# A change to a kernel

A Trainium2 kernel in raw Bass. Each change is traced through the code before it is run; then its result is given, and at the end why.

## The inputs

From the reference program:

~~~python
D_MODEL = 1024
BATCH = 1
SEQ = 256
DEPTH = 1
HEAD_DIM = 64
SCALE = HEAD_DIM ** -0.5
NSA_HEADS = 8
NSA_GROUPS = 2
NSA_HPG = NSA_HEADS // NSA_GROUPS
CMP_LEN = 32
CMP_STRIDE = 16
CMP_HIDDEN = 128
SEL_BLOCK = 64
SEL_TOPN = 8
WINDOW = 256
WIN_QBLOCK = 128
MOBA_HEADS = 4
MOBA_BLOCK = 256
MOBA_TOPK = 3
MEM_LEN = 256
MEM_HEADS = 4
GATHER_QCHUNK = 32
N_BRANCHES = 3
D_FF = -(-8 * D_MODEL // (3 * 256)) * 256
REL_BUCKETS = 32
REL_MAX_DIST = 128
N_BIAS_HEADS = NSA_HEADS + MOBA_HEADS
RMS_EPS = 1e-6
NEG_INF = -1e30
FORCE_SCORE = 1e4
NSA_Q_W = NSA_HEADS * HEAD_DIM
NSA_KV_W = NSA_GROUPS * HEAD_DIM
NSA_GATE_W = NSA_HEADS * 3
MOBA_W = MOBA_HEADS * HEAD_DIM
MEM_W = MEM_HEADS * HEAD_DIM
SPLIT_SIZES = (NSA_Q_W,) + (NSA_KV_W,) * 6 + (NSA_GATE_W,) + (MOBA_W,) * 3 + (MEM_W,) + (D_MODEL,) * N_BRANCHES
IN_WIDTH = sum(SPLIT_SIZES)
kernel_name = 'hybrid_nsa_moba_memory_block'
_drawn_inputs = setup_inputs
def setup_inputs(seed: int = 0) -> dict:
    key = jax.random.key(seed)
    ks = jax.random.split(key, 24)
    def nrm(k, shape, scale):
        return jax.random.normal(k, shape, jnp.float32) * scale
    def gain(k):
        return 1.0 + 0.05 * jax.random.normal(k, (DEPTH, D_MODEL), jnp.float32)
    return {
        'x': nrm(ks[0], (BATCH, SEQ, D_MODEL), 1.0),
        'mem': nrm(ks[1], (BATCH, MEM_LEN, D_MODEL), 1.0),
        'rel_bias': nrm(ks[2], (REL_BUCKETS, N_BIAS_HEADS), 0.1),
        'pre_mix_g': gain(ks[3]),
        'mem_norm_g': gain(ks[4]),
        'post_mix_g': gain(ks[5]),
        'w_in': nrm(ks[6], (DEPTH, D_MODEL, IN_WIDTH), D_MODEL ** -0.5),
        'cmp_pos_k': nrm(ks[7], (DEPTH, CMP_LEN, HEAD_DIM), 0.02),
        'cmp_w1_k': nrm(ks[8], (DEPTH, CMP_LEN * HEAD_DIM, CMP_HIDDEN), (CMP_LEN * HEAD_DIM) ** -0.5),
        'cmp_w2_k': nrm(ks[9], (DEPTH, CMP_HIDDEN, HEAD_DIM), CMP_HIDDEN ** -0.5),
        'cmp_pos_v': nrm(ks[10], (DEPTH, CMP_LEN, HEAD_DIM), 0.02),
        'cmp_w1_v': nrm(ks[11], (DEPTH, CMP_LEN * HEAD_DIM, CMP_HIDDEN), (CMP_LEN * HEAD_DIM) ** -0.5),
        'cmp_w2_v': nrm(ks[12], (DEPTH, CMP_HIDDEN, HEAD_DIM), CMP_HIDDEN ** -0.5),
        'w_mem_kv': nrm(ks[13], (DEPTH, D_MODEL, 2 * MEM_W), D_MODEL ** -0.5),
        'w_nsa_o': nrm(ks[14], (DEPTH, NSA_Q_W, D_MODEL), NSA_Q_W ** -0.5),
        'w_moba_o': nrm(ks[15], (DEPTH, MOBA_W, D_MODEL), MOBA_W ** -0.5),
        'w_mem_o': nrm(ks[16], (DEPTH, MEM_W, D_MODEL), MEM_W ** -0.5),
        'w_mix_out': nrm(ks[17], (DEPTH, D_MODEL, D_MODEL), D_MODEL ** -0.5),
        'pre_ffn_g': gain(ks[18]),
        'post_ffn_g': gain(ks[19]),
        'w_ffn_gate': nrm(ks[20], (DEPTH, D_MODEL, D_FF), D_MODEL ** -0.5),
        'w_ffn_up': nrm(ks[21], (DEPTH, D_MODEL, D_FF), D_MODEL ** -0.5),
        'w_ffn_down': nrm(ks[22], (DEPTH, D_FF, D_MODEL), D_FF ** -0.5),
    }
def setup_inputs(seed=0):
    import zlib
    import numpy as np
    out = dict(_drawn_inputs(seed))
    spreads = {}
    factors = {'mem_norm_g': 2.885, 'cmp_pos_k': 64.0, 'cmp_pos_v': 14.984, 'rel_bias': 3.505}
    for name, (base, spread) in spreads.items():
        noise = np.random.default_rng([zlib.crc32(name.encode()), seed]).standard_normal(out[name].shape)
        drawn = base * np.exp(spread * noise) if base else spread * noise
        out[name] = __import__('jax').numpy.asarray(drawn.astype(out[name].dtype))
    for name, factor in factors.items():
        out[name] = (out[name] * factor).astype(out[name].dtype)
    return out
~~~

## The kernel

This version passes the check below. Parts that the changes do not touch are left out, as marked.

~~~python
from contextlib import ExitStack
import concourse.bass as bass
from concourse import mybir
F32 = mybir.dt.float32
F32R = mybir.dt.float32r
ALU = mybir.AluOpType
ACT = mybir.ActivationFunctionType
AX = mybir.AxisListType.X
P = 128
SEQ = 256
TILES = SEQ // P
D = 1024
KD = D // P
HD = 64
SCALE = HD ** -0.5
NSA_H, GROUPS, HPG = 8, 2, 4
MOBA_H, MEM_H = 4, 4
BIAS_H = NSA_H + MOBA_H
CMP_LEN, CMP_STRIDE, CMP_HID = 32, 16, 128
NCMP = (SEQ - CMP_LEN) // CMP_STRIDE + 1
PAIRS = CMP_LEN // 2
# ... lines 22 to 26 left out
C_Q, C_KC, C_VC, C_KS, C_VS, C_KW, C_VW, C_GN = 0, 512, 640, 768, 896, 1024, 1152, 1280
C_QM, C_KM, C_VM, C_QX, C_GATES = 1304, 1560, 1816, 2072, 2328
ATT_W = C_GATES
SLICE = 512
ATT_TAIL = ATT_W - 4 * SLICE
RAW, SUBS = 4, 4
# ... lines 33 to 35 left out
U_GU, U_DOWN = 32, 54
UNITS = U_DOWN + 2 * KF // 4
V_GATE, V_MOBA, V_GATE_MEM, V_MEM, V_NSA, V_MIX, V_GU, V_DOWN = 24, 40, 42, 50, 52, 56, 2 * U_GU, 2 * U_DOWN
# ... lines 39 to 49 stand in the diff
        jobs.append(("moba", m, Q_MOBA + m, K_MOBA + m, NSA_H + m))
    for m in range(MEM_H):
        jobs.append(("mem", m, Q_MEM + m, K_MEM + m, None))
    for h in range(NSA_H):
        for kind, first in (("sel", K_SEL), ("win", K_WIN)):
# ... lines 55 to 65 left out
def build_layer(nc, a, out, g_scratch):
# ... lines 67 to 69 left out
    gxt, memt = a["gx"], a["memt"].rearrange("(k p) n -> p k n", p=P)
# ... lines 71 to 73 left out
    w_in, w_memkv = rows("w_in"), rows("w_mem_kv")
    w_nsa, w_moba, w_mem, w_mix = rows("w_nsa_o"), rows("w_moba_o"), rows("w_mem_o"), rows("w_mix_out")
    w_gate, w_up, w_down = rows("w_ffn_gate"), rows("w_ffn_up"), rows("w_ffn_down")
    with ExitStack() as ctx:
        def sb(name, shape, dt=F32, stack=ctx):
            return stack.enter_context(nc.sbuf_tensor(name, shape, dt))
        def psum(name, shape):
            return ctx.enter_context(nc.psum_tensor(name, shape, F32))
        def sem(name):
            return ctx.enter_context(nc.semaphore(name))
        raw = sb("raw", [P, RAW, 4, SLICE])
        wh = sb("wh", [P, SUBS, 2, SLICE], F32R)
        wl = sb("wl", [P, SUBS, 2, SLICE], F32R)
        xh = sb("xh", [P, KD, SEQ], F32R)
        with ExitStack() as early:
            gx = sb("gx", [P, G_ROOM + KD * SEQ], F32, early)
# ... lines 90 to 102 stand in the diff
                memt0 = sb("memt0", [P, KD, SEQ], F32, early)
            meml = sb("meml", [P, KD, SEQ], F32R, s)
            mems = sb("mems", [P, TILES, D], F32, s)
        gates = sb("gates", [P, TILES, 3 * D])
        with ExitStack() as s:
            w1 = sb("w1", [P, 2, PAIRS, CMP_HID], F32, s)
# ... lines 109 to 111 left out
        with ExitStack() as s:
# ... lines 113 to 122 left out
            with ExitStack() as early:
                rel = sb("rel", [BUCKETS, BIAS_H], F32, early)
# ... lines 125 to 138 stand in the diff
            w2v = sb("w2v", [CMP_HID, HD], F32, s)
            ckeys = sb("ckeys", [P, GROUPS, 2, 16], F32R, s)
# ... lines 141 to 154 left out
        acc = psum("acc", [P, 2, TILES, 512])
        sbank = psum("sbank", [P, 2, 512])
        ptb = psum("ptb", [P, 512])
        ob = psum("ob", [P, 512])
        quad = [sbank[:, 0], sbank[:, 1], ptb[:], ob[:]]
        loaded = [sem(f"loaded{i}") for i in range(RAW)]
        hi_done = sem("hi_done")
        lo_done = sem("lo_done")
        mm_done = sem("mm_done")
# ... lines 164 to 172 stand in the diff
        zeroed = sem("zeroed")
        dve_c = sem("dve_c")
        ssq_done, root_done, rstd_done = sem("ssq_done"), sem("root_done"), sem("rstd_done")
        tp_done, th_done, tl_done = sem("tp_done"), sem("th_done"), sem("tl_done")
        eps_set, bias_row = sem("eps_set"), sem("bias_row")
# ... lines 178 to 184 stand in the diff
        oh_done, ol_done = sem("oh_done"), sem("ol_done")
        silu_done, prod_done, at_done, ah_done, al_done = (sem("silu_done"), sem("prod_done"), sem("at_done"),
                                                           sem("ah_done"), sem("al_done"))
        y_done, m_done = sem("y_done"), sem("m_done")
        x1_done, fin_done = [sem("x1_done0"), sem("x1_done1")], [sem("fin_done0"), sem("fin_done1")]
        sq_done, sum_done, scaled = sem("sq_done"), sem("sum_done"), sem("scaled")
# ... lines 191 to 199 left out
        def stacked(beta, side):
            kind, first, step, second = QK_BATCHES[beta]
            h0 = first + second * side
            return slice(h0, h0 + step + 1, step)
# ... lines 204 to 209 stand in the diff
            return (dst.rearrange("p (i g d) -> p g i d", g=GROUPS, i=HPG),
                    src.rearrange("p (g i d) -> p g i d", g=GROUPS, i=HPG))
        @block.sync
        def _(sp):
# ... lines 214 to 220 stand in the diff
                    sp.dma_start(dst, src).then_inc(loaded[slot], 32 // len(parts))
            def plain(u, src, k0, c0, w=SLICE):
                unit(u, u % RAW, [(raw[:, u % RAW, :, 0:w], src[:, k0:k0 + 4, c0:c0 + w])])
            def x_columns(k0, k1):
# ... lines 225 to 234 stand in the diff
            def projection(b):
# ... lines 236 to 289 left out
        def _(pool):
            nc.gpsimd.dma_start(rel[:], a["rel_bias"]).then_inc(biasd, 16)
            nc.gpsimd.dma_start(onehot[:], a["onehot"]).then_inc(biasd, 16)
            nc.gpsimd.dma_start(const0[:], a["const0"]).then_inc(constd, 16)
            nc.gpsimd.dma_start(post[:], a["post"]).then_inc(posd, 16)
            nc.gpsimd.memset(klo[:].bitcast(F32), 0.0).then_inc(zeroed, 1)
# ... lines 296 to 322 stand in the diff
            for t, seen in ((0, 7), (1, NCMP)):
                src = tb[:, 0:NSA_H, 96 + P * t:97 + P * t]
# ... lines 325 to 345 left out
            def residual(t):
# ... lines 347 to 351 left out
                nc.gpsimd.tensor_tensor(xs[:, t, SLICE:D], xs[:, t, SLICE:D], y, ALU.add).then_inc(x1_done[1], 1)
            pool.wait_ge(xsd, 16)
            for t in range(TILES):
                residual(t)
# ... lines 356 to 364 stand in the diff
                act.wait_ge(loaded[slot], first_load)
                if not (isinstance(v, int) and v < SUBS):
# ... lines 367 to 375 stand in the diff
                    u = v // 2
                    hi(v, u % RAW, v % 2, width(v), 32 * (u // RAW + 1))
                    split[0] += 1
# ... lines 379 to 383 left out
            def round_hi(r, j):
                act.wait_ge(tp_done, 4 * (r - 2) + j + 1)
                bank = quad[j]
                if r == 3:
                    t, k0 = j // 2, 4 * (j % 2)
# ... lines 389 to 394 left out
                for kk in range(2):
                    k = 2 * j + kk
# ... lines 397 to 418 stand in the diff
            act.wait_ge(xd, 16)
            act.wait_ge(eps_set, 1)
# ... lines 421 to 423 left out
            def evac_cols(b):
# ... lines 425 to 428 left out
                if b == B_MEMKV:
                    dst, i, w = kvm[:, 0, :], 0, SLICE
                else:
                    w, c = width(v_last), pat_col(SLICE * min(b, B_MEMKV))
                    dst, i = pat[:, 0, c:c + w], 1
                src = acc[:, b % 2, 0, 0:w]
                if b == B_ATT:
                    dst, src = pair_queries(dst, src)
                nc.scalar.activation(dst, src, ACT.Copy, scale=rstd[:, i, 0:1]).then_inc(ev[0], 1)
            def high_qk(beta):
                act.wait_ge(qk_pe, beta + 1)
                bank = qk_bank(beta)
                for side in range(2):
                    heads = stacked(beta, side)
                    if QK_BATCHES[beta][0] == "q":
                        ins = nc.scalar.activation(qst[half_rows(side), heads, :], bank[half_rows(side)], ACT.Copy)
                    else:
                        for dst_side in range(2):
# ... lines 447 to 457 stand in the diff
            for k in range(4):
# ... lines 459 to 474 left out
            act.wait_ge(ev[1], B_ATT + 3)
# ... lines 476 to 488 stand in the diff
                    act.wait_ge(ev[t], b)
# ... lines 490 to 503 left out
            for n in range(JOBS + 2):
# ... lines 505 to 508 left out
                if n < JOBS:
                    kind = jobs[n][0]
                    act.wait_ge(x_done, n + 1)
                    src = sbank if kind == "mem" else sx
# ... lines 513 to 607 left out
        @block.vector
# ... lines 609 to 621 stand in the diff
                    lo(v, v // 2 % RAW, v % 2, width(v))
                    split[0] += 1
            chain = [0]
            def link(ins):
                chain[0] += 1
                ins.then_inc(dve_c, 1)
                dve.wait_ge(dve_c, chain[0])
# ... lines 629 to 633 left out
            def round_lo(r, j):
                dve.wait_ge(th_done, 4 * (r - 2) + j + 1)
                bank = quad[j]
                if r == 3:
                    t, k0 = j // 2, 4 * (j % 2)
                    for kk in range(4):
                        k = k0 + kk
                        ins = nc.vector.scalar_tensor_tensor(xl[:, k, P * t:P * t + P], bank[:, P * kk:P * kk + P],
# ... lines 642 to 645 left out
                for kk in range(2):
                    k = 2 * j + kk
                    ins = nc.vector.scalar_tensor_tensor(xl[:, k, :], bank[:, 256 * kk:256 * kk + 256], 0.5,
                                                         xh[:, k, :].bitcast(F32), ALU.mult, ALU.subtract)
                ins.then_inc(tl_done, 1)
            def x_lo(k):
                dve.wait_ge(xh_done, k + 1)
                nc.vector.scalar_tensor_tensor(xl[:, k], xt0[:, k], gcol[:, KD + k:KD + k + 1], xh[:, k].bitcast(F32),
                                               ALU.mult, ALU.subtract).then_inc(xl_done, 1)
            def mem_lo(k):
                dve.wait_ge(memh_done, k + 1)
                nc.vector.scalar_tensor_tensor(meml[:, k], memt0[:, k], gcol[:, k:k + 1], memh[:, k].bitcast(F32),
                                               ALU.mult, ALU.subtract).then_inc(meml_done, 1)
# ... lines 659 to 672 stand in the diff
            nc.vector.memset(grow[:, 0:MASK_W], MASKED / SCALE)
            nc.vector.memset(grow[:, MASK_W + SEQ:G_W], 0.0).then_inc(grow_done, 1)
            def squares_of(i, src, t):
                nc.vector.tensor_tensor_reduce(out=src[:, t], in0=src[:, t], in1=src[:, t], scale=1.0, scalar=0.0, op0=ALU.mult,
                                               op1=ALU.add, accum_out=ssq[:, i, t:t + 1]).then_inc(ssq_done, 1)
# ... lines 678 to 684 left out
            def evac_cols(b):
# ... lines 686 to 688 left out
                if b == B_MEMKV:
                    dst, i, w = kvm[:, 1, :], 0, SLICE
                else:
                    w, c = width(v_last), pat_col(SLICE * min(b, B_MEMKV))
                    dst, i = pat[:, 1, c:c + w], 1
                src = acc[:, b % 2, 1, 0:w]
                if b == B_ATT:
# ... lines 696 to 707 stand in the diff
                    heads = stacked(beta, side)
                    if QK_BATCHES[beta][0] == "q":
                        high, dst = qst[rows, heads, :], qst[half_rows(1 - side), heads, :]
                    else:
                        high, dst = khh[rows, heads, :], klo[rows, heads, :]
                    ins = nc.vector.tensor_tensor(dst, bank[rows], high.bitcast(F32), ALU.subtract)
                ins.then_inc(qk_ev[beta % 2], 1)
            evac_cols(0)
            evac_cols(1)
# ... lines 717 to 730 stand in the diff
            evac_cols(3)
            lo_to(19)
# ... lines 733 to 738 left out
            low_qk(5)
            dve.wait_ge(cmp_act, 1)
# ... lines 741 to 750 stand in the diff
            dve.wait_ge(cmp_act, 2)
            link(nc.vector.scalar_tensor_tensor(hx[:, 2, :], hx[:, 2, :], 1.0, hx[:, 0, :], ALU.add, ALU.mult))
            nc.vector.tensor_scalar(hidk[:], hx[:, 2, 0:2 * NCMP], 0.5, None, ALU.mult)
            dve.wait_ge(zeroed, 4)
            for i in range(HPG):
                ins = nc.vector.tensor_scalar(hidv[:, :, i, 0:NCMP],
                                              hx[:, 2, 2 * NCMP:4 * NCMP].rearrange("p (g c) -> p g c", g=GROUPS),
# ... lines 758 to 764 stand in the diff
                link(nc.vector.tensor_copy(ckeys[half_rows(g), g, 0, 0:NCMP], keys))
                nc.vector.tensor_tensor(ckeys[half_rows(g), g, 1, 0:NCMP], keys, ckeys[half_rows(g), g, 0, 0:NCMP].bitcast(F32),
                                        ALU.subtract)
            dve.wait_ge(zeroed, 5)
# ... lines 769 to 771 left out
            ins.then_inc(cmp_dve, 1)
            low_qk(6)
            evac_cols(5)
# ... lines 775 to 781 stand in the diff
                for g, bank in enumerate((ob, ptb)):
                    hs = slice(HPG * g, HPG * g + HPG)
                    products = bank[:, 0:2 * P].rearrange("p (t h a c) -> p a t h c", t=2, h=HPG, a=2)
                    ins = nc.vector.tensor_tensor(xc[:, :, hs, 0:NCMP], products[:, half, :, :, 0:NCMP],
# ... lines 786 to 807 left out
            for n in range(JOBS + 2):
# ... lines 809 to 842 left out
                if n == CMP_SLOT - 2:
# ... lines 844 to 848 left out
                    for t in range(TILES):
                        f8 = cst[:, 3, NSA_H * t:NSA_H * t + NSA_H]
                        ins = nc.vector.scalar_tensor_tensor(
# ... lines 852 to 946 left out
        def _(pe):
            def product(bank, h, l, k, t, slot, s, w, first, last):
                c = slice(P * t, P * t + P)
                nc.tensor.matmul(bank[:, 0:w], h[:, k, c], wh[:, slot, s, 0:w], start=first, stop=False)
# ... lines 951 to 957 stand in the diff
                                      first and s == 0, last and s == 1)
                    if t == 0 and last:
                        ins.then_inc(acc0_done, 1)
                ins.then_inc(mm_done, 1)
            def free_acc(b):
                if b < 2:
# ... lines 964 to 994 stand in the diff
                            ins = product(acc[:, b % 2, t], h, l, k0 + 2 * i + s, t, v % SUBS, s, SLICE,
                                          first and i == 0 and s == 0, i == subs - 1 and s == 1)
                        if t == 1:
                            ins.then_inc(mm_done, 1)
# ... lines 999 to 1002 left out
            def transpose_bank(r, j, src):
                bank = quad[j]
                if r == 3:
                    t, k0 = j // 2, 4 * (j % 2)
# ... lines 1007 to 1010 left out
                for kk in range(2):
                    for t in range(TILES):
                        ins = nc.tensor.transpose(bank[:, 256 * kk + P * t:256 * kk + P * t + P],
                                                  src[:, t, P * (2 * j + kk):P * (2 * j + kk) + P], ident)
                ins.then_inc(tp_done, 1)
# ... lines 1016 to 1023 stand in the diff
                for t in range(TILES):
                    pe.wait_ge(ev[t], blocks_ready)
                if beta >= 2:
# ... lines 1027 to 1053 stand in the diff
                                           start=True, stop=True)
                ins.then_inc(cmp_pe, 1)
            def logits(dst, q, t, high, low):
                cols = slice(P * t, P * t + P)
# ... lines 1058 to 1082 stand in the diff
            def scores(n):
                kind, _h, q, k, _bh = jobs[n]
                if n == 0:
                    pe.wait_ge(qk_ev[1], 3)
                    pe.wait_ge(qk_ev[0], 4)
# ... lines 1088 to 1093 left out
            def turn(n):
                kind = jobs[n][0]
                pe.wait_ge(p_done, n + 1)
# ... lines 1097 to 1103 stand in the diff
                ins.then_inc(t_done, 1)
            def values(n):
# ... lines 1106 to 1112 left out
                dst = ob[HD * (h % 2):HD * (h % 2) + HD]
# ... lines 1114 to 1128 left out
                nc.tensor.matmul(dst[:, c0:256], v[1], pts[:, n % 2, 256:512 - c0], start=False, stop=ends).then_inc(pv_done, 1)
            for n in range(JOBS + 2):
# ... lines 1131 to 1137 stand in the diff
                            ins = nc.tensor.transpose(ptb[:, 256 * g + P * t:256 * g + P * t + P],
                                                      pcz[:, t, g].rearrange("p i c -> p (i c)"), ident)
# ... lines 1140 to 1224 left out
NAMES = ["x", "mem", "rel_bias", "pre_mix_g", "mem_norm_g", "post_mix_g", "w_in", "cmp_pos_k", "cmp_w1_k", "cmp_w2_k",
         "cmp_pos_v", "cmp_w1_v", "cmp_w2_v", "w_mem_kv", "w_nsa_o", "w_moba_o", "w_mem_o", "w_mix_out",
         "pre_ffn_g", "post_ffn_g", "w_ffn_gate", "w_ffn_up", "w_ffn_down"]
def kernel(**inputs):
# ... lines 1229 to 1232 left out
    arrays = {f"in_{n}": np.ascontiguousarray(inputs[n]) for n in NAMES}
# ... lines 1234 to 1246 stand in the diff
    build_layer(nc, a, out, g_scratch)
    r = run_bass_kernel_spmd(nc, [arrays], core_ids=[0])
    return r.results[0]["out_0"]
~~~

## The check

Each version is built for the chip and then run in the instruction-level simulator with its race detector on. The run must end, and the outputs must be finite and agree with the reference within bounds. A version can fail by a data race, a semaphore race, a deadlock, NaN or inf, wrong values, a read of memory that it has not written, or a refusal by the build. The simulator fills memory that was never written with NaN and refuses most reads of bytes that still belong to an earlier tile.

## Change 1, to the kernel above

~~~diff
--- before.py
+++ after.py
@@ -39,11 +39,13 @@
 JOBS = 24
 Q_NSA, Q_MOBA, Q_MEM, Q_HEADS = 0, 8, 12, 16
 K_MEM, K_SEL, K_WIN, K_MOBA, K_HEADS = 0, 4, 6, 8, 12
-QK_BATCHES = [("q", Q_NSA, 1, 4), ("q", Q_NSA + 2, 1, 4), ("compress", 0, 0, 0), ("k", K_SEL, 2, 1),
+QK_BATCHES = [("compress", 0, 0, 0), ("q", Q_NSA, 1, 4), ("q", Q_NSA + 2, 1, 4), ("k", K_SEL, 2, 1),
               ("q", Q_MOBA, 2, 1), ("k", K_MOBA, 2, 1), ("k", K_MEM, 2, 1), ("q", Q_MEM, 2, 1)]
-QK_COMPRESS, QK_LAST = 2, 7
+QK_COMPRESS, QK_LAST = 0, 7
 G_W, MASK_W = 384, 127
-G_ROOM = 32
+G_ROOM = 64
+PIECES = 8
+CMP_W, CMP_ZERO, CMP_POS = 32, 30, 31
 def job_plan():
     jobs = []
     for m in range(MOBA_H):
@@ -90,13 +92,14 @@
         sb("gains", [P, G_ROOM])
         xl = sb("xl", [P, KD, SEQ], F32R)
         gcol, xt0 = gx[:, 0:3 * KD], gx[:, G_ROOM:].rearrange("p (k n) -> p k n", k=KD)
-        const0 = sb("const0", [P, P + TILES])
+        const0 = sb("const0", [P, P + TILES + GROUPS * NCMP])
+        add_groups = const0[:, P + TILES:]
         ident, row_any = const0[:, 0:P], const0[:, P:P + TILES]
         eps = sb("eps", [P, 1])
         ssq = sb("ssq", [P, 8, TILES])
         part = sb("part", [P, 2, 2, TILES])
         rstd = sb("rstd", [P, 8, TILES])
-        small = sb("small", [P, 40])
+        small = sb("small", [P, 48])
         with ExitStack() as s:
             memh = sb("memh", [P, KD, SEQ], F32R, s)
             with ExitStack() as early:
@@ -125,14 +128,15 @@
                 onehot = sb("onehot", [BUCKETS, SEQ], F32, early)
                 grow = sb("grow", [BIAS_H, G_W], F32, early)
             with ExitStack() as early:
-                kvc = sb("kvc", [P, 2, SEQ], F32, early)
+                sums = sb("sums", [P, 2, CMP_HID], F32, early)
                 hx = sb("hx", [P, 3, 4 * NCMP], F32, early)
                 hidk = sb("hidk", [P, GROUPS * NCMP], F32, early)
+                sb("above_grow", [P, 192], F32, early)
                 hidv = sb("hidv", [P, GROUPS, HPG, 32], F32, early)
-                gcmp = sb("gcmp", [P, 2, PAIRS, GROUPS * NCMP], F32, early)
+                gcmp = sb("gcmp", [P, 2, PAIRS, CMP_W], F32, early)
             sx = sb("sx", [P, 2, 512], F32, s)
             pts = sb("pts", [P, 2, 512], F32, s)
-            post = sb("post", [P, 2, CMP_LEN], F32, s)
+            post = sb("post", [P, 2, PAIRS], F32, s)
             c_km = C_KM - SLICE
             pcz = pat[:, :, c_km:c_km + GROUPS * HPG * 32].rearrange("p t (g i c) -> p t g i c", g=GROUPS, i=HPG)
             w2k = sb("w2k", [CMP_HID, 2, HD], F32, s)
@@ -164,9 +168,9 @@
         acc0_done = sem("acc0_done")
         ev = [sem("ev0"), sem("ev1")]
         xd, xsd, memd, memtd = sem("xd"), sem("xsd"), sem("memd"), sem("memtd")
-        xtd = [sem(f"xtd{i}") for i in range(4)]
+        xtd = [sem(f"xtd{i}") for i in range(5)]
         constd = sem("constd")
-        sub0d = [sem(f"sub0d{i}") for i in range(2)]
+        sub0d, sub2d = [sem(f"sub0d{i}") for i in range(2)], sem("sub2d")
         posd, biasd, cmpd, gpostd = sem("posd"), sem("biasd"), sem("cmpd"), sem("gpostd")
         grow_done, g_stored, tb_d = sem("grow_done"), sem("g_stored"), sem("tb_d")
         out_d = sem("out_d")
@@ -178,7 +182,7 @@
         xh_done, xl_done, memh_done, meml_done = sem("xh_done"), sem("xl_done"), sem("memh_done"), sem("meml_done")
         tbc_done = sem("tbc_done")
         qk_pe, qk_hi, qk_ev = sem("qk_pe"), sem("qk_hi"), [sem("qk_ev0"), sem("qk_ev1")]
-        cmp_g, cmp_pe, cmp_dve, cmp_act = sem("cmp_g"), sem("cmp_pe"), sem("cmp_dve"), sem("cmp_act")
+        cmp_pos, cmp_g, cmp_pe, cmp_dve, cmp_act = sem("cmp_pos"), sem("cmp_g"), sem("cmp_pe"), sem("cmp_dve"), sem("cmp_act")
         s_done, x_done, e_done, r_done, p_done = (sem("s_done"), sem("x_done"), sem("e_done"), sem("r_done"),
                                                   sem("p_done"))
         t_done, te_done, pv_done = sem("t_done"), sem("te_done"), sem("pv_done")
@@ -204,6 +208,8 @@
         def qk_bank(beta):
             bank = ob[:] if beta == QK_LAST else sbank[:, beta % 2]
             return bank.rearrange("p (a n) -> p a n", a=2)
+        def compress_bank(kv):
+            return (sbank[:, 0], ptb[:])[kv][:, 0:SEQ]
         def half_rows(side):
             return slice(HD * side, HD * side + HD)
         def pair_queries(dst, src):
@@ -214,7 +220,8 @@
             def free_slot(u):
                 if isinstance(u, int) and u < RAW:
                     return
-                sp.wait_ge(lo_done, 2 * (u - RAW) + 3)
+                d = u - RAW
+                sp.wait_ge(lo_done, 4 * d + 4 if isinstance(d, int) and d < 2 else 2 * d + 6)
             def unit(u, slot, parts):
                 free_slot(u)
                 for dst, src in parts:
@@ -225,10 +232,15 @@
                 return slice(G_ROOM + SEQ * k0, G_ROOM + SEQ * k1)
             for s in range(2):
                 sp.dma_start(raw[:, 0, s], w_in[:, s, 0:SLICE]).then_inc(sub0d[s], 16)
-            sp.dma_start(gx[:, x_columns(2, 4)], gxt[:, x_columns(2, 4)]).then_inc(xtd[2], 16)
             sp.dma_start(raw[:, 0, 2:4], w_in[:, 2:4, 0:SLICE]).then_inc(loaded[0], 32)
-            sp.dma_start(gx[:, x_columns(4, 8)], gxt[:, x_columns(4, 8)]).then_inc(xtd[3], 16)
-            plain(1, w_in, 4, 0)
+            for half in range(2):
+                k = 4 + 2 * half
+                sp.dma_start(gx[:, x_columns(k, k + 2)], gxt[:, x_columns(k, k + 2)]).then_inc(xtd[3 + half], 16)
+                load = sp.dma_start(raw[:, 1, 2 * half:2 * half + 2], w_in[:, k:k + 2, 0:SLICE])
+                if half == 0:
+                    load.then_inc(sub2d, 16)
+                else:
+                    load.then_inc(loaded[1], 32)
             plain(2, w_in, 0, SLICE)
             plain(3, w_in, 4, SLICE)
             sp.dma_start(x0[:], xf).then_inc(xd, 16)
@@ -296,27 +308,16 @@
             nc.gpsimd.memset(ckeys[:].bitcast(F32), 0.0).then_inc(zeroed, 1)
             nc.gpsimd.memset(tbc[:, 0], MASKED / SCALE).then_inc(zeroed, 1)
             nc.gpsimd.memset(hidv[:], 0.0).then_inc(zeroed, 1)
+            nc.gpsimd.memset(gcmp[:, :, :, CMP_ZERO:CMP_ZERO + 1], 0.0).then_inc(cmp_pos, 1)
+            pool.wait_ge(posd, 16)
+            nc.gpsimd.tensor_copy(gcmp[:, :, :, CMP_POS:CMP_POS + 1], post[:].rearrange("p k (j o) -> p k j o", o=1)).then_inc(cmp_pos, 1)
             pool.wait_ge(mm_done, 4)
             for kv, name in enumerate(("cmp_w1_k", "cmp_w1_v")):
                 nc.gpsimd.dma_start(w1[:, kv], a[name][0].rearrange("(j p) n -> p j n", p=P)).then_inc(cmpd, 16)
             for rep in range(2):
                 nc.gpsimd.dma_start(w2k[:, rep, :], a["cmp_w2_k"][0]).then_inc(cmpd, 16)
             nc.gpsimd.dma_start(w2v[:], a["cmp_w2_v"][0]).then_inc(cmpd, 16)
-            pool.wait_ge(posd, 16)
-            pool.wait_ge(qk_ev[0], 2)
-            pool.wait_ge(zeroed, 4)
-            pieces = 0
-            for kv in range(2):
-                for g in range(GROUPS):
-                    for jj in range(2):
-                        src = kvc[HD * g:HD * g + HD, kv, jj:jj + 1]
-                        pos = post[HD * g:HD * g + HD, kv, jj:jj + 1]
-                        nc.gpsimd.tensor_tensor(
-                            gcmp[HD * jj:HD * jj + HD, kv, :, NCMP * g:NCMP * g + NCMP],
-                            bass.AP(src.tensor, src.offset, [src.ap[0], [2, PAIRS], [CMP_STRIDE, NCMP]]),
-                            bass.AP(pos.tensor, pos.offset, [pos.ap[0], [2, PAIRS], [0, NCMP]]), ALU.add).then_inc(cmp_g, 1)
-                        pieces += 1
-                        pool.wait_ge(cmp_g, pieces)
+            pool.wait_ge(qk_pe, QK_COMPRESS + 1)
             nc.gpsimd.memset(vcz, 0.0).then_inc(zeroed, 1)
             pool.wait_ge(tb_d, 16)
             pool.wait_ge(zeroed, 3)
@@ -356,9 +357,9 @@
             nc.gpsimd.dma_start(gpost[:], bass.AP(a["post_ffn_g"].tensor, 0, [[0, P], [1, D]])).then_inc(gpostd, 16)
         @block.scalar
         def _(act):
-            for s in range(2):
-                cols = slice((0, G_ROOM + SEQ)[s], G_ROOM + SEQ * (s + 1))
-                nc.scalar.dma_start(gx[:, cols], gxt[:, cols]).then_inc(xtd[s], 16)
+            for i, (k0, k1) in enumerate(((0, 1), (1, 2), (2, 4))):
+                cols = slice(G_ROOM + SEQ * k0 if k0 else 0, G_ROOM + SEQ * k1)
+                nc.scalar.dma_start(gx[:, cols], gxt[:, cols]).then_inc(xtd[i], 16)
             nc.scalar.preload_act_table(ACT.Sqrt)
             split = [0]
             def hi(v, slot, half, w, first_load):
@@ -367,9 +368,14 @@
                     act.wait_ge(mm_done, v - SUBS + 1)
                 k = (2 * slot + half) % SUBS
                 nc.scalar.activation(wh[:, k, :, 0:w], raw[:, slot, 2 * half:2 * half + 2, 0:w], ACT.Copy).then_inc(hi_done, 1)
-            def first_hi(s):
-                act.wait_ge(sub0d[s], 16)
-                nc.scalar.activation(wh[:, 0, s], raw[:, 0, s], ACT.Copy).then_inc(hi_done, 1)
+            def first_hi(k):
+                if k < 2:
+                    act.wait_ge(sub0d[k], 16)
+                elif k in (4, 5):
+                    act.wait_ge(sub2d, 16)
+                else:
+                    act.wait_ge(loaded[k // 4], 32)
+                nc.scalar.activation(wh[:, k // 2, k % 2], raw[:, k // 4, k % 4], ACT.Copy).then_inc(hi_done, 1)
             def hi_to(v_end):
                 while split[0] <= min(v_end, 2 * UNITS - 1):
                     v = split[0]
@@ -397,22 +403,17 @@
                     ins = nc.scalar.activation(xh[:, k, :], bank[:, 256 * kk:256 * kk + 256], ACT.Copy, scale=0.5)
                 ins.then_inc(th_done, 1)
             def x_hi(k):
-                if k in (0, 1, 2, 4):
-                    act.wait_ge(xtd[min(k, 3)], 16)
+                act.wait_ge(xtd[k if k < 2 else 1 + k // 2], 16)
                 nc.scalar.activation(xh[:, k], xt0[:, k], ACT.Copy, scale=gcol[:, KD + k:KD + k + 1]).then_inc(xh_done, 1)
             def mem_hi(k):
                 nc.scalar.activation(memh[:, k], memt0[:, k], ACT.Copy, scale=gcol[:, k:k + 1]).then_inc(memh_done, 1)
             def roots(i, t0=0, t1=TILES):
                 nc.scalar.activation(small[:, 2 * i + t0:2 * i + t1], ssq[:, i, t0:t1], ACT.Sqrt, bias=eps[:],
                                      scale=1.0 / D).then_inc(root_done, 1)
-            for s in range(2):
-                x_hi(s)
-                first_hi(s)
-            split[0] = 1
-            for v in range(1, 4):
-                x_hi(2 * v)
-                x_hi(2 * v + 1)
-                hi_to(v)
+            for k in range(PIECES):
+                x_hi(k)
+                first_hi(k)
+            split[0] = SUBS
             def squares_of(i, src, t):
                 nc.scalar.activation(src[:, t], src[:, t], ACT.Square, accum_out=ssq[:, i, t:t + 1]).then_inc(ssq_done, 1)
             hi_to(6)
@@ -447,11 +448,23 @@
                             ins = nc.scalar.activation(khh[half_rows(dst_side), heads, :], bank[half_rows(side)], ACT.Copy)
                 ins.then_inc(qk_hi, 1)
             evac_cols(0)
+            def compress_input(kv):
+                bank = compress_bank(kv)
+                for g in range(GROUPS):
+                    for jj in range(2):
+                        src = bank[HD * g:HD * g + HD, jj:jj + 1]
+                        ins = nc.scalar.activation(gcmp[HD * jj:HD * jj + HD, kv, :, NCMP * g:NCMP * g + NCMP],
+                                                   bass.AP(src.tensor, src.offset, [src.ap[0], [2, PAIRS], [CMP_STRIDE, NCMP]]),
+                                                   ACT.Copy)
+                ins.then_inc(cmp_g, 1)
             evac_cols(1)
             hi_to(11)
-            high_qk(0)
+            act.wait_ge(qk_pe, QK_COMPRESS + 1)
+            compress_input(0)
             hi_to(12)
             high_qk(1)
+            hi_to(13)
+            high_qk(2)
             evac_cols(2)
             hi_to(15)
             act.wait_ge(memtd, 16)
@@ -476,13 +489,12 @@
             nc.scalar.activation(gsig[:], pat[:, :, pat_col(C_GN):pat_col(C_GN) + 3 * NSA_H], ACT.Tanh,
                     scale=0.5).then_inc(cmp_act, 1)
             evac_cols(4)
-            hi_to(23)
-            act.wait_ge(cmp_dve, 1)
+            act.wait_ge(cmp_dve, 2)
             nc.scalar.activation(hx[:, 2, :], hx[:, 1, :], ACT.Tanh, scale=0.7978845608028654).then_inc(cmp_act, 1)
             hi_to(24)
             high_qk(6)
             evac_cols(5)
-            act.wait_ge(cmp_dve, 4)
+            act.wait_ge(cmp_dve, 5)
             nc.scalar.activation(xc[:, :, :, 0:NCMP], xc[:, :, :, 0:NCMP], ACT.Exp, scale=SCALE).then_inc(cmp_act, 1)
             def evac_gate(b, v_last):
                 for t in range(TILES):
@@ -609,13 +621,14 @@
         def _(dve):
             split = [0]
             def lo(v, slot, half, w):
-                dve.wait_ge(hi_done, v + 2)
+                dve.wait_ge(hi_done, v + 1 + SUBS)
                 k = (2 * slot + half) % SUBS
                 nc.vector.tensor_tensor(wl[:, k, :, 0:w], raw[:, slot, 2 * half:2 * half + 2, 0:w],
                                         wh[:, k, :, 0:w].bitcast(F32), ALU.subtract).then_inc(lo_done, 1)
-            def first_lo(s):
-                dve.wait_ge(hi_done, s + 1)
-                nc.vector.tensor_tensor(wl[:, 0, s], raw[:, 0, s], wh[:, 0, s].bitcast(F32), ALU.subtract).then_inc(lo_done, 1)
+            def first_lo(k):
+                dve.wait_ge(hi_done, k + 1)
+                nc.vector.tensor_tensor(wl[:, k // 2, k % 2], raw[:, k // 4, k % 4], wh[:, k // 2, k % 2].bitcast(F32),
+                                        ALU.subtract).then_inc(lo_done, 1)
             def lo_to(v_end):
                 while split[0] <= min(v_end, 2 * UNITS - 1):
                     v = split[0]
@@ -659,14 +672,10 @@
             nc.vector.memset(eps[:], EPS).then_inc(eps_set, 1)
             def reciprocals(i, slot):
                 nc.vector.reciprocal(rstd[:, slot, :], small[:, 2 * i:2 * i + 2]).then_inc(rstd_done, 1)
-            for s in range(2):
-                x_lo(s)
-                first_lo(s)
-            split[0] = 1
-            for v in range(1, 4):
-                x_lo(2 * v)
-                x_lo(2 * v + 1)
-                lo_to(v)
+            for k in range(PIECES):
+                x_lo(k)
+                first_lo(k)
+            split[0] = SUBS
             dve.wait_ge(bias_row, 1)
             nc.vector.tensor_scalar(grow[:, MASK_W:MASK_W + SEQ], ob[0:BIAS_H, 0:SEQ], 1.0 / SCALE, None,
                                     ALU.mult).then_inc(grow_done, 1)
@@ -696,12 +705,18 @@
                     dst, src = pair_queries(dst, src)
                 nc.vector.tensor_scalar(dst, src, rstd[:, i, 1:2], None, ALU.mult).then_inc(ev[1], 1)
             def low_qk(beta):
+                if beta == QK_COMPRESS:
+                    bank = compress_bank(1)
+                    dve.wait_ge(qk_pe, beta + 1)
+                    for g in range(GROUPS):
+                        for jj in range(2):
+                            src = bank[HD * g:HD * g + HD, jj:jj + 1]
+                            ins = nc.vector.tensor_copy(gcmp[HD * jj:HD * jj + HD, 1, :, NCMP * g:NCMP * g + NCMP],
+                                                        bass.AP(src.tensor, src.offset,
+                                                                [src.ap[0], [2, PAIRS], [CMP_STRIDE, NCMP]]))
+                    ins.then_inc(qk_ev[0], 1)
+                    return
                 bank = qk_bank(beta)
-                if beta == QK_COMPRESS:
-                    dve.wait_ge(qk_pe, beta + 1)
-                    dve.wait_ge(g_stored, 16)
-                    nc.vector.tensor_copy(kvc[:], bank).then_inc(qk_ev[0], 1)
-                    return
                 dve.wait_ge(qk_hi, beta + 1 if beta < QK_COMPRESS else beta)
                 for side in range(2):
                     rows = half_rows(side)
@@ -717,14 +732,15 @@
             lo_to(11)
             low_qk(0)
             lo_to(12)
+            dve.wait_ge(zeroed, 1)
             low_qk(1)
+            lo_to(13)
+            low_qk(2)
             evac_cols(2)
-            low_qk(2)
             lo_to(15)
             for k in range(4):
                 mem_lo(k)
             lo_to(16)
-            dve.wait_ge(zeroed, 1)
             low_qk(3)
             for k in range(4, KD):
                 mem_lo(k)
@@ -741,10 +757,13 @@
             link(nc.vector.tensor_scalar(gsig[:], gsig[:], 0.5, 0.5, ALU.mult, ALU.add))
             gview = gsig[:].rearrange("p t (h b) -> p t h b", b=3)
             dve.wait_ge(rstd_done, 2)
+            lo_to(21)
+            dve.wait_ge(cmp_pe, 1)
+            dve.wait_ge(g_stored, 16)
+            nc.vector.tensor_copy(sums[:].rearrange("p k n -> p (k n)"), ob[:, 0:2 * CMP_HID]).then_inc(cmp_dve, 1)
             evac_cols(4)
-            lo_to(23)
-            dve.wait_ge(cmp_pe, 1)
-            link(nc.vector.tensor_copy(hx[:, 0, :], ob[:, 0:4 * NCMP]))
+            dve.wait_ge(cmp_pe, 2)
+            link(nc.vector.tensor_copy(hx[:, 0, :], ob[:, 256:256 + 4 * NCMP]))
             link(nc.vector.tensor_tensor(hx[:, 1, :], hx[:, 0, :], hx[:, 0, :], ALU.mult))
             link(nc.vector.tensor_scalar(hx[:, 1, :], hx[:, 1, :], 0.044715, 1.0, ALU.mult, ALU.add))
             nc.vector.tensor_tensor(hx[:, 1, :], hx[:, 1, :], hx[:, 0, :], ALU.mult).then_inc(cmp_dve, 1)
@@ -758,7 +777,7 @@
                                               0.5, None, ALU.mult)
             ins.then_inc(cmp_dve, 1)
             lo_to(24)
-            dve.wait_ge(cmp_pe, 2)
+            dve.wait_ge(cmp_pe, 3)
             for g in range(GROUPS):
                 keys = ob[half_rows(g), 64 + NCMP * g:64 + NCMP * g + NCMP]
                 nc.vector.tensor_copy(ckeys[half_rows(1 - g), g, 0, 0:NCMP], keys)
@@ -775,7 +794,7 @@
             dve.wait_ge(tbc_done, 2)
             dve.wait_ge(tb_d, 16)
             x16 = xc[:].rearrange("p t h c -> p (t h) c")[:, :, 0:NCMP]
-            dve.wait_ge(cmp_pe, 4)
+            dve.wait_ge(cmp_pe, 5)
             dve.wait_ge(tbc_done, 2)
             dve.wait_ge(tb_d, 16)
             for half, other in ((1, tbc), (0, xc)):
@@ -951,7 +970,7 @@
                 nc.tensor.matmul(bank[:, 0:w], h[:, k, c], wl[:, slot, s, 0:w], start=False, stop=False)
                 return nc.tensor.matmul(bank[:, 0:w], l[:, k, c], wh[:, slot, s, 0:w], start=False, stop=last)
             def sub(v, slot, parity, h, l, k0, w, first, last):
-                pe.wait_ge(lo_done, v + 2)
+                pe.wait_ge(lo_done, v + 1 + SUBS)
                 for t in range(TILES):
                     for s in range(2):
                         ins = product(acc[:, parity, t], h, l, k0 + s, t, slot, s, w,
@@ -964,31 +983,38 @@
                     return
                 for t in range(TILES):
                     pe.wait_ge(ev[t], b - 1)
-            def whole_block(b, v0, subs, h, l, k0=0, w=SLICE, ready=None, after=None, first=0):
+            def whole_block(b, v0, subs, h, l, k0=0, w=SLICE, ready=None, after=None):
                 free_acc(b)
-                for i in range(first, subs):
+                for i in range(subs):
                     if ready is not None:
                         ready(i)
                     sub(v0 + i, (v0 + i) % SUBS, b % 2, h, l, k0 + 2 * i, w, i == 0, i == subs - 1)
                     for work in (after or {}).get(i, ()):
                         work()
-            def first_sub():
-                for s in range(2):
-                    pe.wait_ge(hi_done, s + 1)
+            def first_block(after):
+                for k in range(PIECES):
+                    slot, s = k // 2, k % 2
+                    pe.wait_ge(hi_done, k + 1)
                     for t in range(TILES):
-                        nc.tensor.matmul(acc[:, 0, t], xh[:, s, P * t:P * t + P], wh[:, 0, s], start=(s == 0), stop=False)
-                    pe.wait_ge(xl_done, s + 1)
-                    pe.wait_ge(lo_done, s + 1)
+                        nc.tensor.matmul(acc[:, 0, t], xh[:, k, P * t:P * t + P], wh[:, slot, s], start=(k == 0), stop=False)
+                    pe.wait_ge(xl_done, k + 1)
+                    pe.wait_ge(lo_done, k + 1)
                     for t in range(TILES):
-                        nc.tensor.matmul(acc[:, 0, t], xh[:, s, P * t:P * t + P], wl[:, 0, s], start=False, stop=False)
-                        ins = nc.tensor.matmul(acc[:, 0, t], xl[:, s, P * t:P * t + P], wh[:, 0, s], start=False, stop=False)
-                ins.then_inc(mm_done, 1)
+                        nc.tensor.matmul(acc[:, 0, t], xh[:, k, P * t:P * t + P], wl[:, slot, s], start=False, stop=False)
+                        ins = nc.tensor.matmul(acc[:, 0, t], xl[:, k, P * t:P * t + P], wh[:, slot, s], start=False,
+                                               stop=(k == PIECES - 1))
+                        if t == 0 and k == PIECES - 1:
+                            ins.then_inc(acc0_done, 1)
+                    if s == 1:
+                        ins.then_inc(mm_done, 1)
+                    if k in after:
+                        after[k]()
             def by_tiles(b, v0, subs, h, l, k0, ready=None, after=None, first=True):
                 for t in range(TILES):
                     for i in range(subs):
                         v = v0 + i
                         if t == 0:
-                            pe.wait_ge(lo_done, v + 2)
+                            pe.wait_ge(lo_done, v + 1 + SUBS)
                         if ready is not None and i % 2 == 0:
                             pe.wait_ge(tl_done, ready + 2 * t + i // 2 + 1)
                         for s in range(2):
@@ -1016,8 +1042,6 @@
             def relative_bias():
                 pe.wait_ge(biasd, 2 * 16)
                 nc.tensor.matmul(ob[0:BIAS_H, 0:SEQ], rel[:], onehot[:], start=True, stop=True).then_inc(bias_row, 1)
-            def x_ready(i):
-                pe.wait_ge(xl_done, 2 * i + 2)
             def mem_ready(i):
                 pe.wait_ge(meml_done, 2 * i + 2)
             def qk_batch(beta, blocks_ready, sources):
@@ -1027,27 +1051,37 @@
                     pe.wait_ge(qk_ev[beta % 2], beta // 2)
                 if beta == 0:
                     pe.wait_ge(constd, 16)
+                if beta == 2:
+                    pe.wait_ge(cmp_g, 1)
                 if beta == QK_LAST:
-                    pe.wait_ge(cmp_dve, 4)
+                    pe.wait_ge(cmp_dve, 5)
                 for i, src in enumerate(sources):
+                    dst = compress_bank(i) if beta == QK_COMPRESS else qk_bank(beta)[:, i]
                     for t in range(TILES):
-                        ins = nc.tensor.transpose(qk_bank(beta)[:, i, P * t:P * t + P], src(t), ident)
+                        ins = nc.tensor.transpose(dst[:, P * t:P * t + P], src(t), ident)
                 ins.then_inc(qk_pe, 1)
             def col(c):
                 c = pat_col(c)
                 return lambda t: pat[:, t, c:c + P]
-            def compress_1(part):
-                if part == 0:
-                    pe.wait_ge(cmp_g, 8)
-                    pe.wait_ge(cmpd, 5 * 16)
-                steps = [(kv, j) for kv in range(2) for j in range(PAIRS)]
-                for kv, j in steps[11 * part:11 * part + 11]:
-                    ins = nc.tensor.matmul(ob[:, 2 * NCMP * kv:2 * NCMP * (kv + 1)], w1[:, kv, j, :], gcmp[:, kv, j, :],
-                                           start=(j == 0), stop=(j == PAIRS - 1))
-                if part == 2:
-                    ins.then_inc(cmp_pe, 1)
+            def compress_1():
+                pe.wait_ge(cmp_pos, 2)
+                pe.wait_ge(cmp_g, 1)
+                pe.wait_ge(qk_ev[0], 1)
+                pe.wait_ge(cmpd, 5 * 16)
+                for kv in range(2):
+                    for j in range(PAIRS):
+                        c = 32 * (j % 4)
+                        ins = nc.tensor.matmul(ob[c:c + 32, CMP_HID * kv:CMP_HID * (kv + 1)], gcmp[:, kv, j, :], w1[:, kv, j, :],
+                                               start=(j < 4), stop=(j >= PAIRS - 4))
+                ins.then_inc(cmp_pe, 1)
+            def add_column_groups():
+                pe.wait_ge(cmp_dve, 1)
+                for kv in range(2):
+                    ins = nc.tensor.matmul(ob[:, 256 + 2 * NCMP * kv:256 + 2 * NCMP * (kv + 1)], sums[:, kv], add_groups,
+                                           start=True, stop=True)
+                ins.then_inc(cmp_pe, 1)
             def compress_2():
-                pe.wait_ge(cmp_dve, 2)
+                pe.wait_ge(cmp_dve, 3)
                 nc.tensor.matmul(ob[:, 64:64 + 2 * NCMP], w2k[:].rearrange("p r d -> p (r d)"), hidk[:], start=True, stop=True)
                 for g in range(GROUPS):
                     ins = nc.tensor.matmul(ob[:, 128 + HD * g:128 + HD * g + HD], hidv[:, g].rearrange("p i c -> p (i c)"), w2v[:],
@@ -1058,25 +1092,28 @@
                 nc.tensor.matmul(dst, qst[:, q, cols], high, start=True, stop=False)
                 return nc.tensor.matmul(dst, qst[:, q, cols], low, start=False, stop=True)
             def compressed_scores(g):
-                pe.wait_ge(cmp_dve, 3)
+                pe.wait_ge(cmp_dve, 4)
                 for h in range(HPG * g, HPG * g + HPG):
                     for t in range(TILES):
                         c = 32 * (HPG * t + h % HPG)
                         ins = nc.tensor.matmul((ob, ptb)[g][:, c:c + 32], qst[:, Q_NSA + h, P * t:P * t + P],
                                                ckeys[:, g].rearrange("p a c -> p (a c)"), start=True, stop=True)
                 ins.then_inc(cmp_pe, 1)
-            first_sub()
-            whole_block(0, 0, 4, xh, xl, ready=x_ready, after={1: [relative_bias]}, first=1)
+            still = bass.AP(eps, 0, [[1, P], [0, 512]])
+            pe.wait_ge(eps_set, 1)
+            for w in (512, 512, 256):
+                nc.tensor.matmul(ptb[:, 0:w], still[:, 0:P], still[:, 0:w], start=True, stop=True)
+            first_block(after={5: relative_bias})
             whole_block(1, 4, 4, xh, xl)
-            whole_block(2, 8, 4, xh, xl, after={0: [lambda: qk_batch(0, 1, [col(C_Q), col(C_Q + P)])],
-                                                1: [lambda: qk_batch(1, 1, [col(C_Q + 2 * P), col(C_Q + 3 * P)])],
-                                                3: [lambda: qk_batch(2, 2, [col(C_KC), col(C_VC)])]})
+            whole_block(2, 8, 4, xh, xl, after={0: [lambda: qk_batch(0, 2, [col(C_KC), col(C_VC)])],
+                                                1: [lambda: qk_batch(1, 1, [col(C_Q), col(C_Q + P)])],
+                                                2: [lambda: qk_batch(2, 1, [col(C_Q + 2 * P), col(C_Q + 3 * P)])]})
             whole_block(3, 12, 4, xh, xl, after={1: [lambda: qk_batch(3, 3, [col(C_KS), col(C_KW)])]})
             whole_block(B_MEMKV, 16, 4, memh, meml, ready=mem_ready,
                         after={0: [lambda: qk_batch(4, 4, [col(C_QM), col(C_QM + P)])],
-                               1: [lambda: qk_batch(5, 4, [col(C_KM), col(C_KM + P)]), lambda: compress_1(0)],
-                               2: [lambda: compress_1(1)],
-                               3: [lambda: compress_1(2)]})
+                               1: [lambda: qk_batch(5, 4, [col(C_KM), col(C_KM + P)])],
+                               2: [compress_1],
+                               3: [add_column_groups]})
             whole_block(B_TAIL, 20, 4, xh, xl, w=ATT_TAIL,
                         after={1: [lambda: qk_batch(6, 5, [lambda t: kvm[:, t, 0:P], lambda t: kvm[:, t, P:2 * P]]), compress_2],
                                3: [lambda: compressed_scores(0), lambda: compressed_scores(1)]})
@@ -1097,7 +1134,7 @@
                 if n:
                     pe.wait_ge(te_done, t_count(n) - 1)
                 else:
-                    pe.wait_ge(cmp_dve, 4)
+                    pe.wait_ge(cmp_dve, 5)
                 pieces = [(0, 0), (P, P), (2 * P, 2 * P)] if kind != "mem" else [(0, 0), (2 * P, P), (P, 2 * P), (3 * P, 3 * P)]
                 for src, dst in pieces:
                     ins = nc.tensor.transpose(ptb[:, dst:dst + P], sx[:, n % 2, src:src + P], ident)
@@ -1131,7 +1168,7 @@
                 if n < JOBS:
                     scores(n)
                 if n == CMP_SLOT:
-                    pe.wait_ge(cmp_dve, 5)
+                    pe.wait_ge(cmp_dve, 6)
                     pe.wait_ge(te_done, CMP_SLOT - 1)
                     for g in range(GROUPS):
                         for t in range(TILES):
@@ -1234,13 +1271,15 @@
     rows = np.arange(SEQ).reshape(TILES, P).T
     eye = np.eye(P, dtype=np.float32)
     sees_block = (rows >= CMP_LEN - 1).astype(np.float32)
-    arrays["in_const0"] = np.concatenate([eye, sees_block], axis=1)
+    group_rows = np.eye(CMP_W, GROUPS * NCMP, dtype=np.float32)
+    group_rows[CMP_POS] = 1.0
+    arrays["in_const0"] = np.concatenate([eye, sees_block, np.tile(group_rows, (P // CMP_W, 1))], axis=1)
     arrays["in_onehot"] = bucket_onehot()
     gains = np.concatenate([np.asarray(inputs[n])[0].reshape(KD, P).T for n in ("mem_norm_g", "pre_mix_g", "pre_ffn_g")], axis=1)
     xt = np.asarray(inputs["x"])[0].T.reshape(KD, P, SEQ).transpose(1, 0, 2).reshape(P, KD * SEQ)
     arrays["in_gx"] = np.concatenate([gains, np.zeros((P, G_ROOM - 3 * KD), np.float32), xt], axis=1)
     arrays["in_memt"] = np.ascontiguousarray(np.asarray(inputs["mem"])[0].T)
-    arrays["in_post"] = np.stack([np.tile(np.asarray(inputs[n])[0].T, (2, 1)) for n in ("cmp_pos_k", "cmp_pos_v")], axis=1)
+    arrays["in_post"] = np.stack([np.asarray(inputs[n])[0].reshape(PAIRS, 2 * HD).T for n in ("cmp_pos_k", "cmp_pos_v")], axis=1)
     a = {n[3:]: nc.dram_tensor(n, v.shape, F32, kind="ExternalInput").ap() for n, v in arrays.items()}
     out = nc.dram_tensor("out_0", (1, SEQ, D), F32, kind="ExternalOutput").ap()
     g_scratch = nc.dram_tensor("g_scratch", (BIAS_H, G_W), F32, kind="Internal").ap()
~~~

### Trace

1. Hunks in order.
- Constants: `QK_BATCHES` puts compress first, `G_ROOM` 64, `CMP_W` 32.
- SBUF: `const0` widens to 160 columns, `small` to 48; `kvc` becomes `sums`; `above_grow` is added; `gcmp` is 32 wide; `post` halves.
- Semaphores: `xtd[4]`, `sub2d` and `cmp_pos` are added.
- `compress_bank`: `sbank[:, 0]` and `ptb`.
- SP: `free_slot` counts and loads of `raw[:, 1]`.
- Pool: writes `gcmp` columns 30 and 31; the eight adds and their waits go.
- ACT: three loads, eight-piece split, `compress_input(0)`, `hi_to(13)`; `hi_to(23)` goes.
- DVE: eight-piece split, compress copy, `sums`, `lo_to(21)`.
- PE: matmuls on `still`, `first_block`, `compress_1` in column tiles, `add_column_groups`; cmp counts shift by one.
- Host: `const0` and `post` arrays.

2. Piece counts. Eight pieces give `hi_done` = `lo_done` = 8. For v=4 the wait `v + 1 + SUBS` is 9, the first later increment; v=23 waits for 28 = 8+20. `free_slot`: d=0 needs pieces 0..3, 4; d=1 needs 8; d=2 needs v=5, and 2*2+6=10 = 8+2. All agree. `mm_done` rises on odd k, four times, so `v - SUBS + 1` stays right, and `acc0_done` rises once at k=7, t=0.

3. Is each piece loaded? k=0,1 wait on `sub0d`, 2,3 on `loaded[0]` 32, 4,5 on `sub2d`, 6,7 on `loaded[1]` 32. The source `raw[:, k // 4, k % 4]` matches those DMAs. Unit 5 brings `loaded[1]` to 64, as `32 * (u // RAW + 1)` wants. `x_hi`: k=2,3 use `xtd[2]`, 4,5 `xtd[3]`, 6,7 `xtd[4]`. `xt0` and `xl` both start 64 floats in, since `gains` uses `G_ROOM`.

4. The matmuls on `still`. `eps` has one element per partition, so `[[1, P], [0, 512]]` steps one row in dim 0, as the Trainium skill's SBUF page requires, then stays put. `pe.wait_ge(eps_set, 1)` covers the memset. The output is at most 512 fp32 in `ptb`, one bank, and the next writer is PE itself. Closed.

5. Batch order. Batch 0 waits for `ev` 2, so block 1 with KC and VC is in `pat`. It writes `sbank[:, 0]` and `ptb`; ACT reads the first, DVE the second, in different banks. Batch 1 uses `sbank[:, 1]`. Batch 2 returns to `sbank[:, 0]`: does it overtake ACT? `pe.wait_ge(cmp_g, 1)` follows ACT's last read, and `qk_ev[0]` 1 follows DVE's. Closed. `low_qk(1)` needs `qk_hi` 1, the first `high_qk`; batch 7 needs 7. `qk_ev` ends at 4 and 4, and `scores` wants 3 and 4.

6. Progress through block 2. ACT runs `evac_cols(1)` before `hi_to(11)`, whose v=11 needs `mm_done` 8, all of block 1. PE does sub 8 and batch 0; ACT then compresses and does v=12 on `mm_done` 9. Sub 9 and batch 1 release `high_qk(1)` and v=13 on `mm_done` 10. Sub 10 and batch 2 release `high_qk(2)`. No cycle.

7. `gcmp` contents. The source index is jj + 2j + 16c, at most 1+30+224=255, inside 256. The destination row 64*jj+d matches `w1` row 128j+64jj+d. `post` reshaped to (16, 128) and transposed has the same row order. Columns 0..29 come from ACT (kv 0) and DVE (kv 1), 30 and 31 from Pool: every lhsT byte has a writer. `cmp_pos` 2, `cmp_g` 1 and `qk_ev[0]` 1 order them before PE. Pool's strided columns are unordered with the others' writes but share no byte.

8. Overlay bytes. `rel` 48, `onehot` 1024 and `grow` 1536 sum to 2608. `sums` 1024, `hx` 720, `hidk` 120 and `above_grow` 768 sum to 2632, so `hidv` and `gcmp` begin above `grow`. The sizes up to `gcmp` sum to 2632+1024+4096=7752, the old sum (2048+720+120+1024+3840=7752). `sums` covers `rel` and most of `onehot`, but its copy waits for `g_stored`. Pool now writes `gcmp` early; whether another scope's tensor is live there depends on omitted allocation lines. The shorter `post` shifts the following tensors by 128 bytes, likewise not checkable.

9. `compress_1`. M=32, outputs at partitions 0, 32, 64, 96. `start=(j < 4)` starts each quadrant once per kv. By the Trainium skill's PSUM page a start clears the bank's bits only in the written quadrant; kv 0 is finished when kv 1 starts, and its data remain. Different column tiles may share a bank. The old bias read of `ob` is earlier on DVE than `qk_ev[0]` 1. Closed.

10. Group sum. `sums` is [128 rows, 128 hidden] per kv; `group_rows` is the identity on rows 0..29, zero at row 30, ones at row 31, tiled four times. The result is each of 30 columns plus the position term, [128, 30], at `ob` 256 and 286. DVE reads 256:316. `constd` was waited for at batch 0; `cmp_dve` 1 covers `sums`. Values are right.

11. Cmp counts. `cmp_pe`: products 1, sum 2, second layer 3, scores 4 and 5. `cmp_dve`: sums 1, hx 2, hidden 3, keys 4, xc 5, later 6. The waits 2 and 5 on ACT, 1, 3, 4, 5, 6 on PE, and 1, 2, 3, 5 on DVE fit.

12. Deadlock around the sums? PE issues sub 19, so `mm_done` is 20, then waits for `cmp_dve` 1. DVE runs `lo_to(21)` first, which needs `hi_done` 26. ACT must do v=20 and 21 before `act.wait_ge(cmp_dve, 2)`, since `hi_to(23)` is gone. The deciding ACT lines are left out. If v=21 is there, of `mm_done` it needs only 18, already given by sub 17. After that, `compress_2` needs `cmp_dve` 3, which needs only the tanh; then v=24 needs `mm_done` 21 from sub 20. No cycle is shown by printed lines.

13. The `vcz` memset now waits for `qk_pe` 1 only. That follows the transposes reading KC and VC; the view's definition is left out. Its `zeroed` increment is fifth on Pool, after four Pool memsets, so waits for 4 and 5 retain their order. `pool.wait_ge(posd, 16)` moved ahead of the position copy, its new reader.

14. Space grows by 120+128+32 bytes before the scopes, small. Weighing: no printed line shows a fault. The riskiest new access is the split `gcmp` fill read by `compress_1`, closed by its waits on `cmp_pos`, `cmp_g` and `qk_ev[0]`. The residual risks are the omitted ACT split before `cmp_dve` 2 and the omitted aliases. A pass is expected.

Verdict before the run: it passes the check (chance of passing: 77 in 100).

### Result

The version passed the check. It also gave the right result on a Trainium2 chip.

## Why change 1 passed

A near version failed with a data race:

~~~text
PsumBankConflict: PSUM bank conflict (core 0): Activation READ(sbank) and the earlier DVE READ(sbank) both use PSUM bank 4, partitions 0-31, and nothing orders them: the earlier instruction is DVE instruction #36 and engine Activation is only synchronized with DVE instructions through #33.
Prior Instruction I-1212 : DVE TensorCopy out=[dt.float32@gcmp_set+66048:[[1024, 64], [32, 16], [1, 15]]] in=[dt.float32@sbank_set+257:[[1024, 64], [2, 16], [16, 15]]] 
Current Instruction I-439 : ACT Activation wait:S[qk_pe]>=1 out=[dt.float32@gcmp_set:[[1024, 64], [32, 16], [1, 15]]] in=[dt.float32@sbank_set:[[1024, 64], [2, 16], [16, 15]], 0, 1, 0] func=ActivationFunctionType.Copy 
~~~

From that version to this one (the hunks that bear on the fault; 2 others are left out):

~~~diff
--- before.py
+++ after.py
@@ -209,4 +209,6 @@
             bank = ob[:] if beta == QK_LAST else sbank[:, beta % 2]
             return bank.rearrange("p (a n) -> p a n", a=2)
+        def compress_bank(kv):
+            return (sbank[:, 0], ptb[:])[kv][:, 0:SEQ]
         def half_rows(side):
             return slice(HD * side, HD * side + HD)
@@ -448,8 +450,8 @@
             evac_cols(0)
             def compress_input(kv):
-                bank = qk_bank(QK_COMPRESS)
+                bank = compress_bank(kv)
                 for g in range(GROUPS):
                     for jj in range(2):
-                        src = bank[HD * g:HD * g + HD, kv, jj:jj + 1]
+                        src = bank[HD * g:HD * g + HD, jj:jj + 1]
                         ins = nc.scalar.activation(gcmp[HD * jj:HD * jj + HD, kv, :, NCMP * g:NCMP * g + NCMP],
                                                    bass.AP(src.tensor, src.offset, [src.ap[0], [2, PAIRS], [CMP_STRIDE, NCMP]]),
@@ -704,10 +706,10 @@
                 nc.vector.tensor_scalar(dst, src, rstd[:, i, 1:2], None, ALU.mult).then_inc(ev[1], 1)
             def low_qk(beta):
-                bank = qk_bank(beta)
                 if beta == QK_COMPRESS:
+                    bank = compress_bank(1)
                     dve.wait_ge(qk_pe, beta + 1)
                     for g in range(GROUPS):
                         for jj in range(2):
-                            src = bank[HD * g:HD * g + HD, 1, jj:jj + 1]
+                            src = bank[HD * g:HD * g + HD, jj:jj + 1]
                             ins = nc.vector.tensor_copy(gcmp[HD * jj:HD * jj + HD, 1, :, NCMP * g:NCMP * g + NCMP],
                                                         bass.AP(src.tensor, src.offset,
@@ -1054,6 +1057,7 @@
                     pe.wait_ge(cmp_dve, 5)
                 for i, src in enumerate(sources):
+                    dst = compress_bank(i) if beta == QK_COMPRESS else qk_bank(beta)[:, i]
                     for t in range(TILES):
-                        ins = nc.tensor.transpose(qk_bank(beta)[:, i, P * t:P * t + P], src(t), ident)
+                        ins = nc.tensor.transpose(dst[:, P * t:P * t + P], src(t), ident)
                 ins.then_inc(qk_pe, 1)
             def col(c):
~~~

The easiest place to break is the compress evacuation. After `qk_pe` reaches 1, ACT (`compress_input(0)`) and DVE (`low_qk(QK_COMPRESS)`) both read transposed PSUM data, and neither waits for the other. `compress_bank` keeps this legal by giving kv 0 `sbank[:, 0]` and kv 1 `ptb[:]`, two different banks.

The near version put both halves in `qk_bank(QK_COMPRESS)`, the single bank `sbank[:, 0]`. Its message shows this: DVE I-1212 reads at `sbank_set+257`, which is 256 for kv 1 plus jj = 1, and ACT I-439 reads at `sbank_set`. Both use bank 4, partitions 0-31. Disjoint columns do not help. The message states the conflict, and the Trainium skill's PSUM page says that two engines' reads of one bank and quadrant collide on trn2.

The move adds no overwrite. PE's earlier writes to `ptb` are its own matmuls. DVE's read of `ptb` is complete at `qk_ev[0]` 1, which PE awaits in batch 2 through `pe.wait_ge(qk_ev[beta % 2], beta // 2)`, before its later `ptb` writes. ACT's read of `sbank[:, 0]` is guarded by `pe.wait_ge(cmp_g, 1)`, ahead of batch 2's reuse of that bank.

The trace in hindsight. The forecast was right. Step 5 decided it: it put the two reads "in different banks" and found both guards before batch 2.

Step 12 is false where it says `cmp_dve` 3 "needs only the tanh". Before that increment DVE also executes `dve.wait_ge(cmp_pe, 2)` and `dve.wait_ge(zeroed, 4)`. Both are met, by `add_column_groups` and by the four earlier Pool memsets, so the conclusion stands.

Steps 8 and 12 rested on left-out lines, and step 13 on the omitted definition of `vcz`. The pass settles for the simulator the doubts about early `gcmp` writes, the shifted tensors and the ACT split before `cmp_dve` 2. The chip's right result was reported separately.

To carry over. When one PSUM evacuation is shared between ScalarE and VectorE, check the bank and the quadrant of each read, not just its columns: two unordered reads of one bank and quadrant conflict. After moving one half, check that the new bank's next writer waits for its reader.
